# A change to a kernel

A Trainium2 kernel in Tile. Each change is traced through the code before it is run; then its result is given, and at the end why.

## The reference

~~~python
import numpy as np
def setup_inputs():
    B, S, H = (8, 2048, 2560)
    return {'scores': np.random.randn(B, S, S).astype(np.float32), 'values': np.random.randn(B, S, H).astype(np.float32)}
def reference(scores, values):
    best_j = np.argmax(scores, axis=2)
    B, S, H = values.shape
    b_idx = np.arange(B)[:, None]
    gathered = values[b_idx, best_j, :].copy()
    out = np.zeros_like(values)
    np.add.at(out, (b_idx, best_j, slice(None)), gathered)
    return out.astype(np.float32)
import numpy as _np_drawn
_drawn = setup_inputs
def setup_inputs():
    _np_drawn.random.seed(108825833)
    return _drawn()
~~~

## The kernel

This version passes the check below.

~~~python
from contextlib import ExitStack
import concourse.bass as bass
import concourse.tile as tile
from concourse import bass_utils, mybir
from concourse._compat import with_exitstack
FP32 = mybir.dt.float32
BF16 = mybir.dt.bfloat16
INT32 = mybir.dt.int32
P = 128
@with_exitstack
def kernel_body(
    ctx: ExitStack,
    tc: tile.TileContext,
    scores: bass.AP,
    values: bass.AP,
    out: bass.AP,
):
    nc = tc.nc
    B, S, S2 = scores.shape
    _, _, H = values.shape
    assert S == S2
    NT = S // P
    CH = min(512, S)
    NC = S // CH
    NB = 8
    BIG = float(1 << 24)
    values_flat = values.rearrange("b s h -> (b s) h")
    consts = ctx.enter_context(tc.tile_pool(name="consts", bufs=1))
    spool = ctx.enter_context(tc.tile_pool(name="spool", bufs=7))
    mpool = ctx.enter_context(tc.tile_pool(name="mpool", bufs=4))
    small = ctx.enter_context(tc.tile_pool(name="small", bufs=4))
    cntp = ctx.enter_context(tc.tile_pool(name="cntp", bufs=2))
    idxp = ctx.enter_context(tc.tile_pool(name="idxp", bufs=2))
    psum_c = ctx.enter_context(tc.tile_pool(name="psum_c", bufs=1, space=bass.MemoryType.PSUM))
    psum_t = ctx.enter_context(tc.tile_pool(name="psum_t", bufs=2, space=bass.MemoryType.PSUM))
    ones_bf = consts.tile([P, 1], BF16)
    nc.vector.memset(ones_bf[:], 1.0)
    ident1 = consts.tile([1, 1], FP32)
    nc.vector.memset(ident1[:], 1.0)
    iota_i = consts.tile([P, NT], INT32)
    nc.gpsimd.iota(iota_i[:], pattern=[[P, NT]], base=0, channel_multiplier=1)
    iota_f = consts.tile([P, NT], FP32)
    nc.vector.tensor_copy(iota_f[:], iota_i[:])
    vbig = consts.tile([P, NB * H], FP32)
    nc.vector.memset(vbig[:], 0.0)
    vslot = 0
    for b in range(B):
        cnt_chunks = []
        for c in range(NC):
            cnt_psum = psum_c.tile([1, CH], FP32, name=f"cnt_psum{c}")
            cnt_chunks.append(cnt_psum)
        for t in range(NT):
            s_tile = spool.tile([P, S], FP32)
            nc.sync.dma_start(out=s_tile[:], in_=scores[b, t * P:(t + 1) * P, :])
            negmax = small.tile([P, 1], FP32)
            nc.vector.tensor_reduce(
                out=negmax[:],
                in_=s_tile[:],
                axis=mybir.AxisListType.X,
                op=mybir.AluOpType.max,
                negate=True,
            )
            mask = mpool.tile([P, S], BF16)
            nc.scalar.activation(
                out=mask[:],
                in_=s_tile[:],
                func=mybir.ActivationFunctionType.Sign,
                bias=negmax[:, 0:1],
                scale=1.0,
            )
            for c in range(NC):
                nc.tensor.matmul(
                    out=cnt_chunks[c][:],
                    lhsT=ones_bf[:],
                    rhs=mask[:, c * CH:(c + 1) * CH],
                    start=(t == 0),
                    stop=(t == NT - 1),
                )
        counts_row = small.tile([1, S], FP32)
        for c in range(NC):
            nc.vector.tensor_copy(
                out=counts_row[0:1, c * CH:(c + 1) * CH], in_=cnt_chunks[c][:]
            )
        cnt_t_psum = psum_t.tile([P, NT], FP32)
        for t in range(NT):
            nc.tensor.transpose(
                out=cnt_t_psum[:, t:t + 1],
                in_=counts_row[0:1, t * P:(t + 1) * P],
                identity=ident1[:],
            )
        cnt_sb = cntp.tile([P, NT], FP32)
        nc.vector.tensor_scalar_add(cnt_sb[:], cnt_t_psum[:], float(S))
        m0big = idxp.tile([P, NT], FP32, name="m0big")
        nc.vector.tensor_scalar(
            out=m0big[:],
            in0=cnt_sb[:],
            scalar1=0.0,
            scalar2=BIG,
            op0=mybir.AluOpType.is_equal,
            op1=mybir.AluOpType.mult,
        )
        idx_f = idxp.tile([P, NT], FP32, name="idx_f")
        nc.vector.scalar_tensor_tensor(
            out=idx_f[:],
            in0=m0big[:],
            scalar=float(b * S),
            in1=iota_f[:],
            op0=mybir.AluOpType.add,
            op1=mybir.AluOpType.add,
        )
        idx_i = idxp.tile([P, NT], INT32, name="idx_i")
        nc.vector.tensor_copy(idx_i[:], idx_f[:])
        for t in range(NT):
            v_tile = vbig[:, vslot * H:(vslot + 1) * H]
            vslot = (vslot + 1) % NB
            nc.gpsimd.indirect_dma_start(
                out=v_tile,
                out_offset=None,
                in_=values_flat[:, :],
                in_offset=bass.IndirectOffsetOnAxis(ap=idx_i[:, t:t + 1], axis=0),
                bounds_check=B * S - 1,
                oob_is_err=False,
            )
            if t % 8 < 3:
                nc.vector.tensor_scalar(
                    out=v_tile,
                    in0=v_tile,
                    scalar1=cnt_sb[:, t:t + 1],
                    scalar2=None,
                    op0=mybir.AluOpType.mult,
                )
            else:
                nc.scalar.activation(
                    out=v_tile,
                    in_=v_tile,
                    func=mybir.ActivationFunctionType.Copy,
                    bias=0.0,
                    scale=cnt_sb[:, t:t + 1],
                )
            nc.sync.dma_start(out=out[b, t * P:(t + 1) * P, :], in_=v_tile)
_INS = ['scores', 'values']
_OUTS = [((8, 2048, 2560), 'float32')]
def kernel(**inputs):
    import numpy as _np
    import concourse.bacc as _bacc
    import concourse.tile as _tile
    from concourse import mybir as _mybir
    from concourse.bass_utils import run_bass_kernel_spmd as _run
    nc = _bacc.Bacc("TRN2", target_bir_lowering=False, num_devices=1)
    arrays, args = {}, []
    for name in _INS:
        a = _np.ascontiguousarray(inputs[name])
        if a.dtype.kind in "iu":
            a = a.astype(_np.int64)
        arrays[f"in_{name}_dram"] = a
        args.append(nc.dram_tensor(f"in_{name}_dram", a.shape, _mybir.dt.from_np(a.dtype), kind="ExternalInput").ap())
    for i, (shape, dtype) in enumerate(_OUTS):
        dt = _mybir.dt.from_np(_np.dtype(dtype))
        args.append(nc.dram_tensor(f"out_{i}_dram", shape, dt, kind="ExternalOutput").ap())
    with _tile.TileContext(nc) as tc:
        kernel_body(tc, *args)
    r = _run(nc, [arrays], core_ids=[0])
    got = tuple(r.results[0][f"out_{i}_dram"] for i in range(len(_OUTS)))
    return got[0]
~~~

## The check

Each version is built for the chip and then run in the instruction-level simulator with its race detector on. The run must end, and the outputs must be finite and agree with the reference within bounds. A version can fail by a data race, a semaphore race, a deadlock, NaN or inf, wrong values, a read of memory that it has not written, or a refusal by the build. The simulator fills memory that was never written with NaN and refuses most reads of bytes that still belong to an earlier tile. Tile gives a tile its slot at its first write; tiles of one tag take their slots in the order in which the code first writes them, while other ready work may be reordered; a deadlock over slots is found when the kernel is built.

## Change 1, to the kernel above

~~~diff
--- before.py
+++ after.py
@@ -1,3 +1,4 @@
+import copy
 from contextlib import ExitStack
 import concourse.bass as bass
 import concourse.tile as tile
@@ -6,7 +7,22 @@
 FP32 = mybir.dt.float32
 BF16 = mybir.dt.bfloat16
 INT32 = mybir.dt.int32
+U32 = mybir.dt.uint32
+ALU = mybir.AluOpType
 P = 128
+def copy_rows(nc, out, in_, idx, bound):
+    eng = nc.gpsimd
+    n, h = out.shape
+    src = eng.lower_ap_dma(in_, for_indirect_dma=True)
+    dst = eng.lower_ap_dma(out, for_indirect_dma=True)
+    ind = eng.lower_ap_dma(idx, for_indirect_dma=True)
+    src = copy.replace(src[0], dynamic_ap_info=mybir.DynamicAccessPatternInfo(
+        actual_ap=[[h, n], [1, h]], indirect_dim_max_index=in_.shape[0],
+        offset_expr=[mybir.DynamicAccessPatternOffsetExpr(
+            aff_expr=mybir.DynamicAccessPatternOffsetExprAffExpr(arg_id=1, kind="IndirectArgId"), coef=h)]))
+    ins = mybir.InstDMACopy(name=nc.get_next_instruction_name(), engine=mybir.EngineType.Pool, queue="qPoolDynamic",
+                            mode="Copy", oob_is_err=False, ins=[src, ind[0], mybir.RegisterAccess(regref=bound.name, dtype=mybir.dt.int32)], outs=[dst[0]])
+    return eng.add_instruction(ins)
 @with_exitstack
 def kernel_body(
     ctx: ExitStack,
@@ -20,124 +36,77 @@
     _, _, H = values.shape
     assert S == S2
     NT = S // P
-    CH = min(512, S)
-    NC = S // CH
-    NB = 8
+    last_row = nc.gpsimd.to_reg(B * S - 1)
     BIG = float(1 << 24)
     values_flat = values.rearrange("b s h -> (b s) h")
+    out_flat = out.rearrange("b s h -> (b s) h")
     consts = ctx.enter_context(tc.tile_pool(name="consts", bufs=1))
     spool = ctx.enter_context(tc.tile_pool(name="spool", bufs=7))
-    mpool = ctx.enter_context(tc.tile_pool(name="mpool", bufs=4))
     small = ctx.enter_context(tc.tile_pool(name="small", bufs=4))
-    cntp = ctx.enter_context(tc.tile_pool(name="cntp", bufs=2))
     idxp = ctx.enter_context(tc.tile_pool(name="idxp", bufs=2))
-    psum_c = ctx.enter_context(tc.tile_pool(name="psum_c", bufs=1, space=bass.MemoryType.PSUM))
-    psum_t = ctx.enter_context(tc.tile_pool(name="psum_t", bufs=2, space=bass.MemoryType.PSUM))
-    ones_bf = consts.tile([P, 1], BF16)
-    nc.vector.memset(ones_bf[:], 1.0)
-    ident1 = consts.tile([1, 1], FP32)
-    nc.vector.memset(ident1[:], 1.0)
+    psum_c = ctx.enter_context(tc.tile_pool(name="psum_c", bufs=2, space=bass.MemoryType.PSUM))
     iota_i = consts.tile([P, NT], INT32)
     nc.gpsimd.iota(iota_i[:], pattern=[[P, NT]], base=0, channel_multiplier=1)
-    iota_f = consts.tile([P, NT], FP32)
-    nc.vector.tensor_copy(iota_f[:], iota_i[:])
+    row_f = consts.tile([P, NT], FP32)
+    nc.vector.tensor_copy(row_f[:], iota_i[:])
+    lane_i = consts.tile([P, P], INT32)
+    nc.gpsimd.iota(lane_i[:], pattern=[[1, P]], base=0, channel_multiplier=0)
+    lane_f = consts.tile([P, P], FP32)
+    nc.vector.tensor_copy(lane_f[:], lane_i[:])
+    zrow = consts.tile([P, H], FP32)
+    nc.vector.memset(zrow[:], 0.0)
+    NB = 8
     vbig = consts.tile([P, NB * H], FP32)
-    nc.vector.memset(vbig[:], 0.0)
+    nc.gpsimd.memset(vbig[:], 0.0)
     vslot = 0
     for b in range(B):
-        cnt_chunks = []
-        for c in range(NC):
-            cnt_psum = psum_c.tile([1, CH], FP32, name=f"cnt_psum{c}")
-            cnt_chunks.append(cnt_psum)
+        cnt_ps = psum_c.tile([P, NT], FP32)
         for t in range(NT):
             s_tile = spool.tile([P, S], FP32)
             nc.sync.dma_start(out=s_tile[:], in_=scores[b, t * P:(t + 1) * P, :])
-            negmax = small.tile([P, 1], FP32)
-            nc.vector.tensor_reduce(
-                out=negmax[:],
-                in_=s_tile[:],
-                axis=mybir.AxisListType.X,
-                op=mybir.AluOpType.max,
-                negate=True,
-            )
-            mask = mpool.tile([P, S], BF16)
-            nc.scalar.activation(
-                out=mask[:],
-                in_=s_tile[:],
-                func=mybir.ActivationFunctionType.Sign,
-                bias=negmax[:, 0:1],
-                scale=1.0,
-            )
-            for c in range(NC):
-                nc.tensor.matmul(
-                    out=cnt_chunks[c][:],
-                    lhsT=ones_bf[:],
-                    rhs=mask[:, c * CH:(c + 1) * CH],
-                    start=(t == 0),
-                    stop=(t == NT - 1),
-                )
-        counts_row = small.tile([1, S], FP32)
-        for c in range(NC):
-            nc.vector.tensor_copy(
-                out=counts_row[0:1, c * CH:(c + 1) * CH], in_=cnt_chunks[c][:]
-            )
-        cnt_t_psum = psum_t.tile([P, NT], FP32)
-        for t in range(NT):
-            nc.tensor.transpose(
-                out=cnt_t_psum[:, t:t + 1],
-                in_=counts_row[0:1, t * P:(t + 1) * P],
-                identity=ident1[:],
-            )
-        cnt_sb = cntp.tile([P, NT], FP32)
-        nc.vector.tensor_scalar_add(cnt_sb[:], cnt_t_psum[:], float(S))
-        m0big = idxp.tile([P, NT], FP32, name="m0big")
-        nc.vector.tensor_scalar(
-            out=m0big[:],
-            in0=cnt_sb[:],
-            scalar1=0.0,
-            scalar2=BIG,
-            op0=mybir.AluOpType.is_equal,
-            op1=mybir.AluOpType.mult,
-        )
-        idx_f = idxp.tile([P, NT], FP32, name="idx_f")
-        nc.vector.scalar_tensor_tensor(
-            out=idx_f[:],
-            in0=m0big[:],
-            scalar=float(b * S),
-            in1=iota_f[:],
-            op0=mybir.AluOpType.add,
-            op1=mybir.AluOpType.add,
-        )
-        idx_i = idxp.tile([P, NT], INT32, name="idx_i")
-        nc.vector.tensor_copy(idx_i[:], idx_f[:])
+            mx = small.tile([P, 8], FP32)
+            nc.vector.max(out=mx[:], in_=s_tile[:])
+            am = small.tile([P, 8], U32)
+            nc.vector.max_index(out=am[:], in_max=mx[:], in_values=s_tile[:])
+            lo = small.tile([P, 1], U32)
+            nc.vector.tensor_single_scalar(out=lo[:], in_=am[:, 0:1], scalar=P - 1, op=ALU.bitwise_and)
+            hi = small.tile([P, 1], U32)
+            nc.vector.tensor_single_scalar(out=hi[:], in_=am[:, 0:1], scalar=7, op=ALU.logical_shift_right)
+            oh_lo = small.tile([P, P], BF16)
+            nc.vector.tensor_scalar(out=oh_lo[:], in0=lane_f[:], scalar1=lo[:, 0:1], scalar2=None, op0=ALU.is_equal)
+            oh_hi = small.tile([P, NT], BF16)
+            nc.vector.tensor_scalar(out=oh_hi[:], in0=lane_f[:, 0:NT], scalar1=hi[:, 0:1], scalar2=None, op0=ALU.is_equal)
+            nc.tensor.matmul(out=cnt_ps[:], lhsT=oh_lo[:], rhs=oh_hi[:], start=(t == 0), stop=(t == NT - 1))
+        cnt = idxp.tile([P, NT], FP32)
+        nc.vector.tensor_copy(cnt[:], cnt_ps[:])
+        def row_list(name, op, c):
+            big = idxp.tile([P, NT], FP32, name=name + "_big")
+            nc.vector.tensor_scalar(out=big[:], in0=cnt[:], scalar1=c, scalar2=BIG, op0=op, op1=ALU.mult)
+            rf = idxp.tile([P, NT], FP32, name=name + "_f")
+            nc.vector.scalar_tensor_tensor(out=rf[:], in0=big[:], scalar=float(b * S), in1=row_f[:], op0=ALU.add, op1=ALU.add)
+            ri = idxp.tile([P, NT], INT32, name=name + "_i")
+            nc.vector.tensor_copy(ri[:], rf[:])
+            return ri
+        one_i = row_list("one", ALU.not_equal, 1.0)
+        zero_i = row_list("zero", ALU.is_gt, 0.0)
+        many_i = row_list("many", ALU.is_lt, 2.0)
         for t in range(NT):
             v_tile = vbig[:, vslot * H:(vslot + 1) * H]
             vslot = (vslot + 1) % NB
             nc.gpsimd.indirect_dma_start(
-                out=v_tile,
-                out_offset=None,
-                in_=values_flat[:, :],
-                in_offset=bass.IndirectOffsetOnAxis(ap=idx_i[:, t:t + 1], axis=0),
-                bounds_check=B * S - 1,
-                oob_is_err=False,
-            )
-            if t % 8 < 3:
-                nc.vector.tensor_scalar(
-                    out=v_tile,
-                    in0=v_tile,
-                    scalar1=cnt_sb[:, t:t + 1],
-                    scalar2=None,
-                    op0=mybir.AluOpType.mult,
-                )
-            else:
-                nc.scalar.activation(
-                    out=v_tile,
-                    in_=v_tile,
-                    func=mybir.ActivationFunctionType.Copy,
-                    bias=0.0,
-                    scale=cnt_sb[:, t:t + 1],
-                )
-            nc.sync.dma_start(out=out[b, t * P:(t + 1) * P, :], in_=v_tile)
+                out=v_tile, out_offset=None, in_=values_flat[:, :],
+                in_offset=bass.IndirectOffsetOnAxis(ap=many_i[:, t:t + 1], axis=0),
+                bounds_check=B * S - 1, oob_is_err=False)
+            copy_rows(nc, out[b, t * P:(t + 1) * P, :], values_flat[:, :], one_i[:, t:t + 1], last_row)
+            nc.gpsimd.indirect_dma_start(
+                out=out_flat[:, :], out_offset=bass.IndirectOffsetOnAxis(ap=zero_i[:, t:t + 1], axis=0),
+                in_=zrow[:], in_offset=None,
+                bounds_check=B * S - 1, oob_is_err=False)
+            nc.scalar.activation(out=v_tile, in_=v_tile, func=mybir.ActivationFunctionType.Copy, bias=0.0, scale=cnt[:, t:t + 1])
+            nc.gpsimd.indirect_dma_start(
+                out=out_flat[:, :], out_offset=bass.IndirectOffsetOnAxis(ap=many_i[:, t:t + 1], axis=0),
+                in_=v_tile, in_offset=None,
+                bounds_check=B * S - 1, oob_is_err=False)
 _INS = ['scores', 'values']
 _OUTS = [((8, 2048, 2560), 'float32')]
 def kernel(**inputs):
~~~

### Trace

1. Hunks in order.
   - Header: adds `import copy`, `U32`, `ALU`, and `copy_rows`, a hand-built `InstDMACopy` on the Pool queue that gathers rows DRAM to DRAM.
   - Setup: adds the register `last_row` (16383) and `out_flat` [16384, 2560]. Pools `mpool`, `cntp` and `psum_t` go, and `psum_c` gets two buffers. New constants are `row_f`, `lane_i`, `lane_f` and `zrow`. The `vbig` memset moves to Pool.
   - Count loop: Sign plus four matmuls become max, max_index, two one-hots and one matmul into `cnt_ps` [128, 16].
   - Index lists: one list becomes three through `row_list`.
   - Output loop: gather of `many`, `copy_rows` of `one`, scatter of zeros, scale on ScalarE, scatter of `many`.

2. Count arithmetic. `am[:, 0:1]` holds the argmax j. `scalar=P - 1` with `bitwise_and` gives j mod 128, and the shift by 7 gives j // 128, between 0 and 15. For j = 2047 they are 127 and 15. `lane_f` uses `pattern=[[1, P]]` with `channel_multiplier=0`, so column k holds k in every partition. The one-hots are therefore [128, 128] and [128, 16]. `lhsT.T @ rhs` gives `cnt_ps[lo, hi]`, the number of rows among these 128 whose argmax is hi*128 + lo. Values 0 and 1 are exact in bf16, and the sums stay at or below 2048 in fp32.

3. Does the layout of `cnt` match the row numbers? `row_f` comes from `pattern=[[P, NT]]` and `channel_multiplier=1`, so element (p, t) is p + 128t. That is lo + 128*hi, the same cell.

4. Is a uint32 pointer scalar against an fp32 tensor legal? `scalar1=lo[:, 0:1]` is a [P, 1] operand. The Trainium skill, on VectorE scalar operands, states that such an operand can be read at its own 1-, 2- or 4-byte dtype and is converted on load. Values up to 127 are exact. The bitwise and and the shift run on raw bits with uint32 in and out. Whether the builder adds a narrower check than the chip's is not printed.

5. Is the PSUM group sound? `cnt_ps` takes 64 bytes per partition, padded to one bank; two buffers use two banks. `start=(t == 0)` opens on trip 0, trips 1 to 14 accumulate, and trip 15 stops. Only one group writes the bank. `cnt` is copied out after trip 15, a read that Tile orders behind the matmul. Batch 2 reuses the bank of batch 0 only after that copy.

6. Slots for the lists. Three calls of `row_list` write `big`, `rf` and `ri`. If the tag were the variable name, three live `ri` tiles would want two slots. The names differ (`one_i`, `zero_i`, `many_i`), and the earlier code kept four live tiles `cnt_psum{c}` in a pool of one buffer each, which is only possible where `name=` separates them. So each list has its own pair of slots. `cnt` has two slots; batch 2 waits for the ScalarE reads of batch 0, and those depend on nothing from batch 2.

7. Space. `spool` is 7*8192 = 57344 bytes, `vbig` 81920, `zrow` 10240; the rest is a few KiB. The total is near 155 KB, well below 208 KiB, and the removed mask and counts_row buffers freed more than `zrow` costs.

8. Do the three lists partition the rows? `one` adds 2^24 where the count is not 1, `zero` where it is above 0, `many` where it is below 2. A count of 0 is live only in `zero`, 1 only in `one`, 2 or more only in `many`. A disabled index is at least 2^24, above 16383, and rounding above 2^24 cannot bring it back. `oob_is_err=False` skips it. So each row of `out` is written exactly once and no repeated destination is live inside a scatter.

9. Stale bytes in `v_tile`. On its first use, rows outside `many` hold the memset zero. On a later trip, say t = 8 in slot 0, a row skipped by the gather still holds its previous product. It is multiplied by a `cnt` of 0 or 1, because a count of 2 or more is always fetched fresh. Nothing grows, nothing is NaN, and the scatter skips that row. The expected value count * values[b, j] reaches the live rows.

10. `copy_rows` for t = 3, b = 1: dst is `out[1, 384:512, :]`, n = 128, h = 2560. The index element for partition p is 2048 + 384 + p when the count is 1. `coef=h` with `actual_ap=[[h, n], [1, h]]` makes the source offset index*2560, a whole row. `arg_id=1` names `ins[1]`, which is `ind[0]`; `ins[2]` carries the bound 16383. Source row equals destination row, so a live element copies itself to its place. A skipped index leaves the destination row unwritten, which the other scatters fill. DRAM on both sides suits a DMA, and there is no cast.

11. Is the hand-built instruction seen by Tile? It carries lowered access patterns for `values_flat`, the index tile and `out`, and it enters through `eng.add_instruction`, on the same Pool engine. Tile's hook works per instruction on reads and writes, so the index read would be ordered after `nc.vector.tensor_copy(ri[:], rf[:])`. The internals of `lower_ap_dma` are not printed.

12. Can the writes to `out` race? `copy_rows` declares 128 rows of `out`, and both scatters declare `out_flat[:, :]`, so declared footprints overlap. The Trainium skill says that DMAs on one engine and queue are not ordered by that queue, so Pool order alone would settle nothing. What protects the bytes is the disjoint live rows of step 8; and under declared footprints the overlap is a write-after-write that Tile tracks and turns into waits.

13. Neighbours. The scale reads `v_tile` after the gather and the last scatter reads it after the scale. The gather eight trips later writes the slot after that scatter, all through accesses of `vbig`. `zrow` is set by VectorE before the first scatter reads it. `last_row` is set on Pool ahead of all its users.

14. Max and max_index. `in_values` is [128, 2048], `mx` and `am` are [128, 8]. Column 0 is the greatest value and its index. Ties of a row maximum are rare with random fp32, and a first-match index agrees with argmax.

15. Weighing. No printed line yields a wrong count, an unwritten row or a slot cycle. The riskiest access is the DRAM to DRAM gather in `copy_rows`; `arg_id=1`, `coef=h` and the `outs=[dst[0]]` declaration close its addressing and its ordering. The remaining doubt is a builder refusal of that instruction, or of the uint32 scalar, and after that a race over `out`. The forecast is that the version passes.

Verdict before the run: it passes the check (chance of passing: 72 in 100).

### Result

The version passed the check.

## Why change 1 passed

A near version produced NaN or inf:

~~~text
NonfiniteError: v_tile_346 has 243200 nan elements, 74.21875%
~~~

From that version to this one:

~~~diff
--- before.py
+++ after.py
@@ -42,6 +42,5 @@
     out_flat = out.rearrange("b s h -> (b s) h")
     consts = ctx.enter_context(tc.tile_pool(name="consts", bufs=1))
-    spool = ctx.enter_context(tc.tile_pool(name="spool", bufs=8))
-    vpool = ctx.enter_context(tc.tile_pool(name="vpool", bufs=6))
+    spool = ctx.enter_context(tc.tile_pool(name="spool", bufs=7))
     small = ctx.enter_context(tc.tile_pool(name="small", bufs=4))
     idxp = ctx.enter_context(tc.tile_pool(name="idxp", bufs=2))
@@ -57,4 +56,8 @@
     zrow = consts.tile([P, H], FP32)
     nc.vector.memset(zrow[:], 0.0)
+    NB = 8
+    vbig = consts.tile([P, NB * H], FP32)
+    nc.gpsimd.memset(vbig[:], 0.0)
+    vslot = 0
     for b in range(B):
         cnt_ps = psum_c.tile([P, NT], FP32)
@@ -89,7 +92,8 @@
         many_i = row_list("many", ALU.is_lt, 2.0)
         for t in range(NT):
-            v_tile = vpool.tile([P, H], FP32)
+            v_tile = vbig[:, vslot * H:(vslot + 1) * H]
+            vslot = (vslot + 1) % NB
             nc.gpsimd.indirect_dma_start(
-                out=v_tile[:], out_offset=None, in_=values_flat[:, :],
+                out=v_tile, out_offset=None, in_=values_flat[:, :],
                 in_offset=bass.IndirectOffsetOnAxis(ap=many_i[:, t:t + 1], axis=0),
                 bounds_check=B * S - 1, oob_is_err=False)
@@ -99,8 +103,8 @@
                 in_=zrow[:], in_offset=None,
                 bounds_check=B * S - 1, oob_is_err=False)
-            nc.scalar.activation(out=v_tile[:], in_=v_tile[:], func=mybir.ActivationFunctionType.Copy, bias=0.0, scale=cnt[:, t:t + 1])
+            nc.scalar.activation(out=v_tile, in_=v_tile, func=mybir.ActivationFunctionType.Copy, bias=0.0, scale=cnt[:, t:t + 1])
             nc.gpsimd.indirect_dma_start(
                 out=out_flat[:, :], out_offset=bass.IndirectOffsetOnAxis(ap=many_i[:, t:t + 1], axis=0),
-                in_=v_tile[:], in_offset=None,
+                in_=v_tile, in_offset=None,
                 bounds_check=B * S - 1, oob_is_err=False)
 _INS = ['scores', 'values']
~~~

The place most easily broken is the partial fill of `v_tile`. The gather takes its rows from `many_i`. Indices of rows with counts below 2 carry 2^24, exceed `B * S - 1`, and are skipped under `oob_is_err=False`. The `nc.scalar.activation` then reads all 128 rows, fetched or not.

`nc.gpsimd.memset(vbig[:], 0.0)` keeps this right. `vbig` is one tile that lives for the whole kernel, so a skipped row holds zero or an older finite product, and multiplying by 0 or 1 keeps it finite. The last scatter uses the same `many_i` and drops that row.

The near version took `v_tile = vpool.tile([P, H], FP32)` on every trip, and no memset filled that tile. The message counts 243200 NaN elements in `v_tile_346`. A tile has 128 * 2560 = 327680, so 243200 is 95 whole rows, or 74.21875%. Thirty-three rows were fetched. About 26% of rows should have a count of 2 or more when 2048 random choices fall on 2048 rows, close to 33 of 128.

The deciding rule comes from the checker: it fills memory that was never written with NaN, and here the rows that the gather skipped kept that fill. The message shows it met. Which trip made `v_tile_346` is not printed.

The trace in hindsight. The forecast was right. Step 9 decided it: first use finds the memset zero, later trips find an old product times 0 or 1, and the scatter skips the row. Step 8 supports it, since the three lists split counts 0, 1 and 2 or more. Step 7's main terms recount to 149504 bytes. Step 15 ranks `copy_rows` as the riskiest access, while the near run broke at the partial gather that step 9 had closed. Steps 4 and 11 left open the builder's check of the uint32 scalar and the internals of `lower_ap_dma`; the pass settles the first for build and simulator and shows no fault from the second, whose internals stay unprinted. Step 12's waits between the overlapping declared writes rest on unprinted tracking; no race was reported, and the chip was not run.

To carry over. When a gather that skips out-of-bounds indices fills a tile that a later instruction reads in full, check who wrote the skipped rows: a tile kept for the whole kernel and set once is covered, a fresh pool tile on each trip is not.
